# A change to a kernel

A Trainium2 kernel in Tile. Each change is traced through the code before it is run; then its result is given, and at the end why.

## The inputs

From the reference program:

~~~python
D_MODEL = 1024
BATCH = 1
SEQ = 512
DEPTH = 2
GRID_W = 64
CTX_LEN = 256
N_EVEN = (DEPTH + 1) // 2
N_ODD = DEPTH // 2
S5_WIDTH = D_MODEL // 2
S5_H = 16
S5_GROUPS = S5_WIDTH // S5_H
S5_P = 64
CONV_WIDTH = D_MODEL - S5_WIDTH
CONV_K = 31
IN_EVEN = S5_WIDTH + 2 * CONV_WIDTH
POOL_WINDOWS = (2, 4, 8, 16)
POOL_GROUPS = len(POOL_WINDOWS)
POOL_CH = D_MODEL // POOL_GROUPS
D_FF = 4 * D_MODEL
N_MOD = 6
EPS = 1e-6
DT_MIN = 1e-3
DT_MAX = 1e-1
LAMBDA_RE_MAX = -1e-4
kernel_name = 'hybrid_s5_conformer_pool_dit'
~~~

The reference program's inputs, by name, type and shape:

~~~text
x: float32 [1, 512, 1024]
c: float32 [1, 1024]
ctx: float32 [1, 256, 1024]
c_ctx: float32 [1024]
w_ada: float32 [2, 1024, 6144]
b_ada: float32 [2, 6144]
norm_mix_g: float32 [2, 1024]
norm_mlp_g: float32 [2, 1024]
w_in: float32 [1, 1024, 1536]
w_out: float32 [1, 1024, 1024]
s5_lam_re: float32 [1, 2, 32, 64]
s5_lam_im: float32 [1, 2, 32, 64]
s5_log_step: float32 [1, 2, 32]
s5_b_re: float32 [1, 2, 32, 64, 16]
s5_b_im: float32 [1, 2, 32, 64, 16]
s5_c_re: float32 [1, 2, 32, 16, 64]
s5_c_im: float32 [1, 2, 32, 16, 64]
s5_d: float32 [1, 512]
s5_w_glu: float32 [1, 512, 512]
conv_w: float32 [1, 31, 512]
conv_b: float32 [1, 512]
conv_ln_g: float32 [1, 512]
conv_ln_b: float32 [1, 512]
pool_w: float32 [1, 4, 256, 256]
pool_b: float32 [1, 4, 256]
pool_scale: float32 [1, 1024]
mlp_w1: float32 [2, 1024, 4096]
mlp_w2: float32 [2, 4096, 1024]
final_g: float32 [1024]
~~~

## The kernel

This version passes the check below. Parts that the changes do not touch are left out, as marked.

~~~python
import math
import numpy as np
import concourse.bass as bass
import concourse.tile as tile
from concourse import mybir
F32 = mybir.dt.float32
F32R = mybir.dt.float32r
I32 = mybir.dt.int32
AF = mybir.ActivationFunctionType
OP = mybir.AluOpType
PSUM = bass.MemoryType.PSUM
DRAM = bass.MemoryType.DRAM
D = 1024
L = 512
LC = 256
KT = 8
NG = 32
PH = 16
T = 8
NCH = L // T
NCC = LC // T
NJ = NCH + NCC
FF = 4096
EPS = 1e-6
CONVK = 31
WINS = (2, 4, 8, 16)
NLEV = 8
GQ = 4
NST = NG // GQ
VP = L + 31
X4 = L + 28
SLOT = 544
RING0 = (3, 2, 2)
RING1 = (4, 3, 3)
NTMP = 6
FILL = ("v0", "c0", "v1 v2", "c1 v3", "a2", "c2 a2", "a2", "a3 c3 a3", "")
NREST = (1, 1, 1, 1, 2, 2, 2, 2)
NB = 16
LB = 5
CORD = ((), (), (0,), (1,), (2, 3), (4, 5), (6,), (7,))
SLOTS = dict(e=7, g=4, cv=3)
HALF = (slice(0, L // 2), slice(L // 2, L))
POOLSRC = (slice(0, 264), slice(264, L))
# ... lines 44 to 49 left out
GELU_C = 2.0 * math.sqrt(2.0 / math.pi)
SM = {}
_o = 0
for _n, _w in (("c", 16), ("bada", 96), ("g", 40), ("posr", 32), ("posc", 256), ("cw", 128), ("cv", 12),
               ("pb", 8), ("psc", 8), ("cnt", 32)):
    SM[_n] = (_o, _w)
    _o += _w
SMW = _o
def body(tc, I, out, dbg=None):
    nc = tc.nc
    V, S, G, PE = nc.vector, nc.scalar, nc.gpsimd, nc.tensor
    dma = nc.sync.dma_start
    def tt(e, o, a, b, op):
        e.tensor_tensor(o, a, b, op=op)
    def mul(e, o, a, b):
        e.tensor_tensor(o, a, b, op=OP.mult)
    def add(e, o, a, b):
        e.tensor_tensor(o, a, b, op=OP.add)
    def sub(e, o, a, b):
        e.tensor_tensor(o, a, b, op=OP.subtract)
    def ts(o, a, s1, op0, s2=None, op1=None):
        if s2 is None:
            V.tensor_scalar(o, a, s1, None, op0=op0)
        else:
            V.tensor_scalar(o, a, s1, s2, op0=op0, op1=op1)
    def stt(o, a, s, b, op0, op1):
        V.scalar_tensor_tensor(o, a, s, b, op0=op0, op1=op1)
    def f(ap):
        return ap.bitcast(F32)
    def copy(e, o, a):
        if e is S:
            S.activation(o, a, AF.Copy)
        else:
            e.tensor_copy(o, a)
    def split(o_h, o_l, src, eh, el):
        copy(eh, o_h, src)
        sub(el, o_l, src, f(o_h))
    def mm3(ps, wh, wl, xh, xl, first, last):
        PE.matmul(ps, wh, xh, start=first, stop=False)
        PE.matmul(ps, wh, xl, start=False, stop=False)
        PE.matmul(ps, wl, xh, start=False, stop=last)
    with tc.tile_pool(name="persist", bufs=1) as P, tc.tile_pool(name="ps", bufs=1, space=PSUM) as PS:
        nh = P.tile([128, KT, L], F32R, name="nh")
        nl = P.tile([128, KT, L], F32R, name="nl")
        sm = P.tile([128, SMW], F32, name="sm")
        ident = P.tile([128, 128], F32, name="ident")
        ones = P.tile([128, 128], F32, name="ones")
        mod = P.tile([128, 2, 6, KT], F32, name="mod")
        def smv(n):
            o, w = SM[n]
            return sm[:, o:o + w]
# ... lines 101 to 103 left out
        def rsqrt_small(ps_ap, m, n, scale):
            x = P.tile([128, 4], F32, name="rs_x", tag="rs_x", bufs=2)[:m, :n]
            yi = P.tile([128, 4], I32, name="rs_y", tag="rs_y", bufs=2)[:m, :n]
            t = P.tile([128, 4], F32, name="rs_t", tag="rs_t", bufs=2)[:m, :n]
            y = f(yi)
            ts(x, ps_ap, scale, OP.mult, EPS, OP.add)
            ts(yi, x.bitcast(I32), -0.5, OP.mult, 1597463007.0, OP.add)
            for _ in range(3):
                mul(V, t, y, y)
                stt(t, x, -0.5, t, OP.mult, OP.mult)
                stt(y, t, 1.5, y, OP.add, OP.mult)
            return y
        def blocks(ntok):
            nj = -(-ntok // 128)
            while ntok % nj:
                nj += 1
            return nj, ntok // nj
        def bcast_rsqrt(sums, ntok, dim):
            nj, m = blocks(ntok)
            ps = bank("ps_ms", "m")
            for j in range(nj):
                for i, sq in enumerate(sums):
                    PE.matmul(ps[:m, j:j + 1], sq[:, j * m:(j + 1) * m], ones[:, 0:1], start=i == 0,
                              stop=i == len(sums) - 1)
            y = rsqrt_small(ps[:m, :nj], m, nj, 1.0 / dim)
            dg = tmp("dg")[:m, 0:ntok]
            mul(V, dg.rearrange("p (a b) -> p a b", a=nj), ident[:m, None, :m].to_broadcast([m, nj, m]),
                y[:, :, None].to_broadcast([m, nj, m]))
            pr = bank("ps_r", "m")
            PE.matmul(pr[:, :ntok], ones[:m], dg, start=True, stop=True)
            return pr[:, :ntok]
        def bank(nm, tag):
            return PS.tile([128, 512], F32, name=nm, tag=tag, bufs=dict(s=4, c=2, m=1, n=1)[tag])
        def tmp(nm, n=512, dt=F32):
            return P.tile([128, 512], dt, name=nm, tag="t", bufs=NTMP)[:, :n]
        def htile(nm, shape):
            return P.tile(shape, F32, name=nm, tag="H", bufs=1)
# ... lines 141 to 143 left out
        G.affine_select(out=ident, in_=ident, compare_op=OP.not_equal, fill=1.0, base=0,
                        pattern=[[-1, 128]], channel_multiplier=1)
        class Ring:
            def __init__(self, pool, bufs):
                self.pool, self.bufs = pool, bufs
            def raw(self, src, shape):
                w = self.pool.tile([128] + list(shape), F32, name="wraw", tag="wraw", bufs=self.bufs[0])
                dma(w, src)
                return w
            def get(self, src, shape, eh=S, el=V):
                w = self.raw(src, shape)
                wh = self.pool.tile([128] + list(shape), F32R, name="whi", tag="whi", bufs=self.bufs[1])
                wl = self.pool.tile([128] + list(shape), F32R, name="wlo", tag="wlo", bufs=self.bufs[2])
                split(wh, wl, w, eh, el)
                return wh, wl
        posr = smv("posr").rearrange("p (d r) -> p d r", d=4)
        posc = smv("posc").rearrange("p (d r) -> p d r", d=4)
        def load_x(t):
            for d0 in range(0, KT, 2):
                dma(t[:, d0:d0 + 2], I["xT"][:, d0:d0 + 2])
        def add_pos(e, t, d):
            hv = t[:, d].rearrange("p (r c) -> p r c", r=8)
            pe = posr[:, d, :, None] if d < 4 else posc[:, d - 4, None, :]
            add(e, hv, hv, pe.to_broadcast([128, 8, 64]))
        def sumsq(h, tk):
            n = tk.stop - tk.start
            acc = tmp("acc", n)
            for d in range(KT):
                if d == 0:
                    S.activation(acc, h[:, d, tk], AF.Square)
                else:
                    q = tmp("sq", n)
                    S.activation(q, h[:, d, tk], AF.Square)
                    add(V, acc, acc, q)
            return acc
        def norm_mod(h, tk, a, b):
            acc = sumsq(h, tk)
            n = tk.stop - tk.start
            R = bcast_rsqrt([acc], n, D)
            for d in range(KT):
                t = tmp("tn", n)
                mul(V, t, h[:, d, tk], R)
                yield d, t, a(d), b(d)
        def mlp_norm(h, l, tk):
            for d, t, a, b in norm_mod(h, tk, lambda d: mod[:, l, 4, d:d + 1], lambda d: mod[:, l, 3, d:d + 1]):
                S.activation(t, t, AF.Identity, bias=b, scale=a)
                split(nh[:, d, tk], nl[:, d, tk], t, V, G)
        def mixer0(P0):
            ring = Ring(P0, RING0)
            PG = P0.tile([128, 2, NG, T], F32, name="PG")
            PO = P0.tile([128, 2, NG, T], F32, name="PO")
            ph = P0.tile([128, 2, NLEV, NG], F32, name="ph")
            R8 = P0.tile([128, NG], F32, name="R8")
            EB = P0.tile([128, 2, NG, NB], F32, name="EB")
            Bb = P0.tile([128, 2, NG, PH], F32, name="Bb")
            Cc = P0.tile([128, 2, NG, PH], F32, name="Cc")
            dsk = P0.tile([PH, NG], F32, name="dsk")
            S2 = P0.tile([128, KT, 32], F32, name="S2")
            sel = P0.tile([128, 32], F32, name="sel")
            def w4(nm, tag, dt=F32, n=512):
                w = SLOT if tag == "cv" else 512
                return P0.tile([128, w], dt, name=nm, tag=tag, bufs=SLOTS[tag])[:, :n]
            lre = P0.tile([128, NG], F32, name="lre")
            lim = P0.tile([128, NG], F32, name="lim")
            lst = P0.tile([128, NG], F32, name="lst")
            dma(lst, I["lst"])
            dma(lre, I["lam"][:, 0])
            x0 = htile("x0", [128, KT, L])
            load_x(x0)
            ctx = P0.tile([128, KT, LC], F32, name="ctx", tag="A")
            G.memset(S2, 0.0)
            cs = P0.tile([128, 2, KT], F32, name="cs")
            cT = smv("c").rearrange("p (v k) -> p v k", v=2)
            S.activation(cs, cT, AF.Sigmoid)
            mul(V, S2[:, :, 0:2].rearrange("p k v -> p v k"), cT, cs)
            V.tensor_reduce(sel, ident.rearrange("p (j r) -> p r j", j=4), axis=mybir.AxisListType.X, op=OP.add)
            def ada_half(src):
                r = []
                for i in range(2):
                    w = w4("wah", "g")
                    dma(w.rearrange("p (k m) -> p k m", m=128), src[:, 4 * i:4 * i + 4])
                    r += [w[:, k * 128:k * 128 + 128] for k in range(4)]
                return r
            def ada_full(src):
                w = ring.raw(src, [KT, 128])
                return [w[:, k] for k in range(KT)]
            def ada_pe(srcs, ld, tag="n"):
                n = len(srcs)
                ws = [l(src) for l, src in zip(ld, srcs)]
                def go():
                    ps = bank("ps_ada", tag)
                    for i, w in enumerate(ws):
                        for kt in (0, 2, 4, 6, 1, 3, 5, 7):
                            j = kt // 2
                            PE.matmul(ps[32 * j:32 * j + 32, i * 128:i * 128 + 128], S2[:, kt, :], w[kt],
                                      start=kt % 2 == 0, stop=kt % 2 == 1, tile_position=(0, 32 * j))
                    a = P0.tile([128, 256], F32, name="ada", tag="ada", bufs=1)[:, :n * 128]
                    copy(S, a, ps[:, 0:n * 128])
                    p2 = ps[:, 256:256 + 2 * n]
                    for i in range(n):
                        PE.matmul(p2[:, 2 * i:2 * i + 2], a[:, i * 128:i * 128 + 128], sel[:, 0:2], start=True, stop=True)
                    return p2.rearrange("p (m v) -> p m v", v=2)
                return go
            scr = P0.tile([128, NG * 128], F32, name="scr", tag="U")
            used = [0]
            def small(n=NG, dt=F32):
                r = scr[:, used[0]:used[0] + n]
                used[0] += n
                return r.bitcast(dt) if dt is not F32 else r
            sx = P0.tile([128, 2, L], F32, name="sx", tag="ysb")
            Rs = [small(L), small(LC)]
            def norm_x():
                for d in range(KT):
                    add_pos(EPOS[d], x0, d)
                    if d < 2:
                        S.activation(sx[:, d], x0[:, d], AF.Square)
                    else:
                        q = w4("sq", "cv")
                        S.activation(q, x0[:, d], AF.Square)
                        add(V, sx[:, d % 2], sx[:, d % 2], q)
                copy(S, Rs[0], bcast_rsqrt([sx[:, 0], sx[:, 1]], L, D))
            def norm_c():
                qs = []
                for d in range(0, KT, 2):
                    q = w4("sq", "cv")
                    S.activation(q.rearrange("p (a b) -> p a b", a=2), ctx[:, d:d + 2], AF.Square)
                    if qs:
                        add(G, qs[0], qs[0], q)
                    qs.append(q)
                copy(S, Rs[1], bcast_rsqrt([qs[0][:, 0:LC], qs[0][:, LC:2 * LC]], LC, D))
            Br_, Bi_ = (P0.tile([128, NG * PH], F32, name="Bx", tag="K2", bufs=2) for _ in range(2))
            ux = [bank("ux", "s") for _ in range(4)]
            uc = [bank("uc", "c") for _ in range(2)]
            ab = P0.tile([128, KT, 2, 2], F32, name="ab")
            adas, wus = {}, {}
# ... lines 279 to 291 left out
            def u_ada(d):
                p2 = adas[d]()
                bd = bada[:, 0].rearrange("p (m d) -> p m d", d=KT)[:, 0:2, d, None].to_broadcast([128, 2, 2])
                add(V, ab[:, d], p2, bd)
                ts(ab[:, d, 1], ab[:, d, 1], 1.0, OP.add, gv[:, 0, d:d + 1], OP.mult)
            whl = {}
            def u_mod(src, R, n, d, v, oh, ol):
                t = tmp("tn", n)
                mul(V, t, src, R)
                t2 = tmp("tm", n)
                S.activation(t2.rearrange("p (k c) -> p k c", k=T), t.rearrange("p (c k) -> p k c", k=T),
                             AF.Identity, bias=ab[:, d, 0, v:v + 1], scale=ab[:, d, 1, v:v + 1])
                split(oh, ol, t2, V, G)
            def u_mm(xh, xl, d, dst):
                wh, wl = whl[d]
                for i, ps in enumerate(dst):
                    ks = slice(128 * i, 128 * i + 128)
                    PE.matmul(ps, xh[:, ks], wh, start=d == 0, stop=False)
                    PE.matmul(ps, xh[:, ks], wl, start=False, stop=False)
                    PE.matmul(ps, xl[:, ks], wh, start=False, stop=d == KT - 1)
            def w_step(d):
                whl[d] = w4("wuh", "e", F32R), w4("wul", "e", F32R)
                split(*whl[d], wus[d], S, V)
            def x_step(d):
                u_mod(x0[:, d], Rs[0], L, d, 0, nh[:, d], nl[:, d])
                u_mm(nh[:, d], nl[:, d], d, ux)
            def c_step(d):
                c2 = w4("c2", "cv", F32R)
                ch, cl = c2[:, 0:LC], c2[:, LC:2 * LC]
                u_mod(ctx[:, d], Rs[1], LC, d, 1, ch, cl)
                u_mm(ch, cl, d, uc)
            def expm(x, n, e_out, em_out):
# ... lines 324 to 333 left out
                s = f(ki)
                if e_out is not None:
                    stt(e_out, p, 1.0, s, OP.add, OP.mult)
                if em_out is not None:
                    ts(em_out, s, -1.0, OP.add)
                    mul(V, p, p, s)
                    add(V, em_out, em_out, p)
            def cmul(e, orr, oi, ar, ai, br, bi, t):
                mul(e[0], orr, ar, br)
                mul(e[1], t, ai, bi)
                sub(e[2], orr, orr, t)
                mul(e[3], oi, ar, bi)
                mul(e[4], t, ai, br)
                add(e[5], oi, oi, t)
            dt_, a2, ea, em = small(), small(2 * NG), small(2 * NG), small(2 * NG)
            PW = small(2 * (T + 1) * NG).rearrange("p (r k q) -> p r k q", r=2, q=NG)
            def discretise():
                ts(lre, lre, -1e-4, OP.min)
                expm(lst, NG, dt_, None)
                mul(V, a2[:, 0:NG], lre, dt_)
                ts(a2[:, NG:2 * NG], a2[:, 0:NG], float(T), OP.mult)
                expm(a2, 2 * NG, ea, em)
                V.tensor_copy(R8, ea[:, NG:2 * NG])
                NA = 2 * NG
# ... lines 358 to 387 left out
                mul(V, lmi, ea[:, 0:NG], ph[:, 1, 0])
                mul(V, PW[:, 0, 1], ea[:, 0:NG], ph[:, 0, 0])
                n = 1
                tpw = small(4 * NG)
                while n < T:
                    pr, pi = (PW[:, x, n][:, None, :].to_broadcast([128, n, NG]) for x in (0, 1))
                    cmul([V] * 6, PW[:, 0, n + 1:2 * n + 1], PW[:, 1, n + 1:2 * n + 1], PW[:, 0, 1:n + 1],
                         PW[:, 1, 1:n + 1], pr, pi, tpw[:, :n * NG].rearrange("p (a b) -> p a b", a=n))
                    n *= 2
                den, t1, cfr, cfi = small(), small(), small(), small()
                mul(V, den, lre, lre)
                mul(V, t1, lim, lim)
                add(V, den, den, t1)
                V.reciprocal(den, den)
                mul(V, cfr, lmr, lre)
                mul(V, t1, lmi, lim)
                add(V, cfr, cfr, t1)
                mul(V, cfr, cfr, den)
                mul(V, cfi, lmi, lre)
                mul(V, t1, lmr, lim)
                sub(V, cfi, cfi, t1)
                mul(V, cfi, cfi, den)
                for ri in range(2):
                    copy(S, PG[64:128, ri], PW[64:128, ri, 7::-1, :].rearrange("p a b -> p b a"))
                    copy(S, PG[0:64, ri], PW[0:64, ri, 0:8, :].rearrange("p a b -> p b a"))
                    copy(S, PO[0:64, ri], PW[0:64, ri, 1:9, :].rearrange("p a b -> p b a"))
                    copy(S, PO[64:128, ri], PW[64:128, ri, 8:0:-1, :].rearrange("p a b -> p b a"))
                return cfr, cfi
            def discretise_b(cfr, cfi):
                def bc(ap):
                    return ap[:, :, None].to_broadcast([128, NG, PH])
                def gh(t):
                    return t.rearrange("p (g h) -> p g h", g=NG)
                t = gh(w4("tb", "cv")[:, :512])
                cmul(E_B, Bb[:, 0], Bb[:, 1], gh(Br_), gh(Bi_), bc(cfr), bc(cfi), t)
            def phases():
                te = small(NG * NB // 2)
                G.memset(EB[:, 0, :, 0:1], 1.0)
                G.memset(EB[:, 1, :, 0:1], 0.0)
                n, lv = 1, 1
                while n < NB:
                    pr, pi = (ph[:, x, lv, :, None].to_broadcast([128, NG, n]) for x in (0, 1))
                    cmul(E_EB, EB[:, 0, :, n:2 * n], EB[:, 1, :, n:2 * n], EB[:, 0, :, 0:n], EB[:, 1, :, 0:n], pr, pi,
                         te[:, 0:NG * n].rearrange("p (q m) -> p q m", q=NG))
                    n *= 2
                    lv += 1
            def step_params(st):
                qs = slice(GQ * st, GQ * st + GQ)
                Or = P0.tile([128, GQ, T + 2, PH], F32, name="Or", tag="Or", bufs=2)
                Oi = P0.tile([128, GQ, T + 2, PH], F32, name="Oi", tag="Oi", bufs=2)
                def pk(ap):
                    return ap[:, qs, :, None].to_broadcast([128, GQ, T, PH])
                def hk(ap):
                    return ap[:, qs, None, :].to_broadcast([128, GQ, T, PH])
                def v4(t):
                    return t.rearrange("p (q k h) -> p q k h", q=GQ, k=T)
                gr = w4("gr", "g")
                gi = w4("gi", "g")
                t = v4(w4("tg", "g"))
                cmul(E_G[st], v4(gr), v4(gi), pk(PG[:, 0]), pk(PG[:, 1]), hk(Bb[:, 0]), hk(Bb[:, 1]), t)
                GT = P0.tile([128, GQ, 2, 128], F32, name="GT", tag="GT", bufs=1)
                for qp in range(GQ // 2):
                    ps = bank("ps_g", "m")
                    for q2 in range(2):
                        for ri in range(2):
                            qq = qp * 2 + q2
                            PE.transpose(ps[:, (q2 * 2 + ri) * 128:(q2 * 2 + ri + 1) * 128],
                                         (gr, gi)[ri][:, qq * 128:(qq + 1) * 128], ident)
                    copy(S, GT[:, qp * 2:qp * 2 + 2].rearrange("p a b c -> p (a b c)"), ps)
                Er = P0.tile([128, GQ, NJ], F32, name="Er", tag="Er", bufs=2)
                Ei = P0.tile([128, GQ, NJ], F32, name="Ei", tag="Ei", bufs=2)
                te = w4("te", "g")
                copy(S, Er[:, :, 0:NB], EB[:, 0, qs])
                copy(S, Ei[:, :, 0:NB], EB[:, 1, qs])
                n, lv = NB, LB
                while n < NJ:
                    m = min(n, NJ - n)
                    pr, pi = (ph[:, x, lv, qs][:, :, None].to_broadcast([128, GQ, m]) for x in (0, 1))
                    cmul(E_E[st], Er[:, :, n:n + m], Ei[:, :, n:n + m], Er[:, :, 0:m], Ei[:, :, 0:m], pr, pi,
                         te[:, 0:GQ * m].rearrange("p (q m) -> p q m", q=GQ))
                    n += m
                    lv += 1
                Rt = P0.tile([128, GQ, NJ], F32, name="Rt", tag="Rt", bufs=1)
                G.memset(Rt[:, :, 0:1], 0.0)
                copy(S, Rt[:, :, 1:NJ], R8[:, qs][:, :, None].to_broadcast([128, GQ, NJ - 1]))
                t = v4(w4("to", "g"))
                om = slice(1, T + 1)
                cmul(E_O[st], Or[:, :, om], Oi[:, :, om], pk(PO[:, 0]), pk(PO[:, 1]), hk(Cc[:, 0]), hk(Cc[:, 1]), t)
                S.activation(Oi[:, :, om], Oi[:, :, om], AF.Copy, scale=-1.0)
                for lo, x in ((0, 0), (64, T + 1)):
                    copy(S, Or[lo:lo + 64, :, x], Cc[lo:lo + 64, 0, qs])
                    S.activation(Oi[lo:lo + 64, :, x], Cc[lo:lo + 64, 1, qs], AF.Copy, scale=-1.0)
                kf, kb = bank("ps_k", "m"), bank("ps_k", "n")
                for qq in range(GQ):
                    q = GQ * st + qq
                    for lo, ps, t0 in ((0, kf, 0), (64, kb, 2)):
                        for ri, Ox in ((0, Or), (1, Oi)):
                            PE.matmul(ps[32 * qq:32 * qq + PH, 0:T * PH],
                                      Bb[lo:lo + 64, ri, q],
                                      Ox[lo:lo + 64, qq, t0:t0 + T].rearrange("p a b -> p (a b)"), start=ri == 0,
                                      stop=ri == 1, tile_position=(lo, 32 * qq))
                n = (T - 1) * PH
                stage = P0.tile([PH, GQ, 15 * PH], F32, name="stage", tag="stage", bufs=1)
                for qq in range(GQ):
                    r = slice(32 * qq, 32 * qq + PH)
                    copy(S, stage[:, qq, 0:n], kb[r, 0:n])
                    copy(S, stage[:, qq, n:], kf[r, 0:T * PH])
                    q = GQ * st + qq
                    stt(stage[:, qq, n:n + PH], ident[0:PH, 0:PH], dsk[:, q:q + 1], stage[:, qq, n:n + PH], OP.mult, OP.add)
                    add(V, stage[:, qq, n:n + PH], stage[:, qq, n:n + PH], kb[r, n:n + PH])
                Kt = P0.tile([128, GQ * T * PH], F32, name="Kt", tag="K2", bufs=2).rearrange("p (q m) -> p q m", q=GQ)
                for k in range(T):
                    dma(Kt[16 * k:16 * k + 16], stage[:, :, PH * k:PH * k + T * PH])
                return dict(Or=Or, Oi=Oi, Kt=Kt, GT=GT, Er=Er, Ei=Ei, Rt=Rt)
            def step_main(st, W, ysb):
                q0 = GQ * st
                vs = []
                for ri in range(2):
                    ps = bank("ps_v", "s")
                    for qq in range(GQ):
                        o = ps[:, qq * NJ:(qq + 1) * NJ]
                        g = W["GT"][:, qq, ri]
                        PE.matmul(o[0:64], g[:, 0:64], U[:, q0 + qq, 0:NJ], start=True, stop=True, tile_position=(0, 0))
                        PE.matmul(o[64:128], g[:, 64:128], U[:, q0 + qq, 127:31:-1], start=True, stop=True,
                                  tile_position=(0, 64))
                    vs.append(ps[:, 0:GQ * NJ].rearrange("p (q j) -> p q j", q=GQ))
                def wj(nm, n=NJ):
                    return w4(nm, "e")[:, 0:GQ * n].rearrange("p (q j) -> p q j", q=GQ)
                rr, ri_, tv, tw = wj("rr"), wj("ri"), wj("tv"), wj("tw")
                mul(V, rr, vs[0], W["Er"])
                mul(V, tv, vs[1], W["Ei"])
                add(E_RA[0], rr, rr, tv)
                mul(V, ri_, vs[1], W["Er"])
                mul(V, tw, vs[0], W["Ei"])
                sub(E_RA[1], ri_, ri_, tw)
                def fl(x):
                    return x.rearrange("p q j -> p (q j)")
                V.tensor_tensor_scan(fl(rr), fl(W["Rt"]), fl(rr), initial=0.0, op0=OP.mult, op1=OP.add)
                V.tensor_tensor_scan(fl(ri_), fl(W["Rt"]), fl(ri_), initial=0.0, op0=OP.mult, op1=OP.add)
                js = slice(NCC - 1, NJ - 1)
                sc = []
                for a, b, op, eh in (("Er", "Ei", OP.subtract, E_UA[0]), ("Ei", "Er", OP.add, E_UA[1])):
                    x, y, s_ = wj("ua", NCH), wj("ub", NCH), wj("sc", NCH)
                    mul(E_UM[0], x, W[a][:, :, js], rr[:, :, js])
                    mul(E_UM[1], y, W[b][:, :, js], ri_[:, :, js])
                    tt(eh, s_[0:64], x[0:64], y[0:64], op)
                    tt(eh, s_[64:128, :, NCH - 1::-1], x[64:128], y[64:128], op)
                    sc.append(s_)
                ps = bank("ps_y", "s")
                for i in range(GQ // 2):
                    for x in range(3):
                        for gh in range(2):
                            qq = i * 2 + gh
                            lh = (U[:, q0 + qq, NCC:NJ], sc[0][:, qq], sc[1][:, qq])[x]
                            rh = (W["Kt"][:, qq], W["Or"][:, qq, 1:T + 1].rearrange("p a b -> p (a b)"),
                                  W["Oi"][:, qq, 1:T + 1].rearrange("p a b -> p (a b)"))[x]
                            PE.matmul(ps[64 * gh:64 * gh + 64, i * 128:(i + 1) * 128], lh, rh, start=x == 0,
                                      stop=x == 2, tile_position=(0, 64 * gh))
                ni = GQ // 2
                i0 = (st % (NST // 2)) * ni
                S.activation(ysb[:, :, i0:i0 + ni].rearrange("p k i h -> p i k h"),
                             ps[:, 0:ni * 128].rearrange("p (i k h) -> p i k h", i=ni, k=T), AF.Copy)
            def y_out(bb, ysb):
                xs = [w4("yx", "e"), w4("yx", "e")]
                for k4 in range(2):
                    ps = bank("ps_t", "m")
                    for k in range(4):
                        PE.transpose(ps[:, k * 128:(k + 1) * 128],
                                     ysb[:, k4 * 4 + k].rearrange("p i h -> p (i h)"), ident)
                    for gh in range(2):
                        dst = xs[gh].rearrange("p (c k) -> p k c", k=T)[:, k4 * 4:k4 * 4 + 4]
                        src = ps.rearrange("p (k g c) -> p g k c", k=4, g=2)[:, gh]
                        copy(S, dst, src)
                for gh in range(2):
                    x = xs[gh]
                    t = tmp("ge")
                    S.activation(t, x, AF.Square)
                    ts(t, t, 0.044715, OP.mult, 1.0, OP.add)
                    mul(V, t, t, x)
                    S.activation(t, t, AF.Sigmoid, scale=GELU_C)
                    mul(V, t, t, x)
                    b = 2 * bb + gh
                    split(nh[:, b], nl[:, b], t, V, G)
            def vgt(j):
                pss = []
                for m in range(2):
                    wh, wl = ring.get(I["win_vg"][2 * j + m], [KT, 128], el=E_WL)
                    ps = bank("ps_vg", "c")
                    for kt in range(KT):
                        mm3(ps, wh[:, kt], wl[:, kt], nh[:, kt], nl[:, kt], kt == 0, kt == KT - 1)
                    pss.append(ps)
                sg = w4("sg", "cv")
                S.activation(sg, pss[0], AF.Sigmoid)
                vp = w4("vpad", "cv", n=VP)
                G.memset(vp[:, 0:15], 0.0)
                G.memset(vp[:, L + 15:VP], 0.0)
                mul(V, vp[:, 15:15 + L].rearrange("p (c k) -> p k c", k=T),
                    pss[1].rearrange("p (k c) -> p k c", k=T), sg.rearrange("p (k c) -> p k c", k=T))
                return vp
            def conv(j, vp):
                for cg in range(4):
                    for tap in range(4):
                        dma(x4[32 * tap:32 * tap + 32, cg], vp[32 * cg:32 * cg + 32, tap:tap + X4])
                ps = bank("ps_cv", "c")
                for tg in range(8):
                    for cg in range(4):
                        PE.matmul(ps[32 * cg:32 * cg + 32], CW[:, j, cg, tg], x4[:, cg, 4 * tg:4 * tg + L],
                                  start=tg == 0, stop=tg == 7, tile_position=(0, 32 * cg))
                c = cvt[:, 4 * X4 + j * L:4 * X4 + (j + 1) * L]
                S.activation(c, ps, AF.Identity, bias=cv[:, 0, j:j + 1])
                return c
            def conv_norm(cacc):
                s, t = w4("ln1", "e"), w4("ln2", "e")
                add(G, s, cacc[0], cacc[1])
                add(G, t, cacc[2], cacc[3])
                add(G, s, s, t)
                pm = bank("ps_mu", "n")
                PE.matmul(pm, ones, s, start=True, stop=True)
                mu = w4("mu", "e")
                S.activation(mu, pm, AF.Copy, scale=1.0 / 512)
                for j in range(4):
                    sub(E_LN[j], cacc[j], cacc[j], mu)
                s2 = w4("ln3", "e")
                for j in range(4):
                    if j == 0:
                        S.activation(s2, cacc[j], AF.Square)
                    else:
                        t = w4("ln4", "e")
                        S.activation(t, cacc[j], AF.Square)
                        add(V, s2, s2, t)
                R = bcast_rsqrt([s2], L, 512)
                for j in range(4):
                    xn = cacc[j]
                    mul(V, xn, xn, R)
                    t = w4("ln5", "e")
                    S.activation(t, xn, AF.Sigmoid, bias=cv[:, 2, j:j + 1], scale=cv[:, 1, j:j + 1])
                    S.activation(xn, xn, AF.Identity, bias=cv[:, 2, j:j + 1], scale=cv[:, 1, j:j + 1])
                    mul(V, xn, xn, t)
                    split(nh[:, 4 + j], nl[:, 4 + j], xn, V, G)
            QS = []
            u_load(0)
            u_ada(0)
            norm_x()
            u_load(1)
            w_step(0)
            x_step(0)
            u_ada(1)
            norm_c()
            cf = None
            for d in range(1, KT):
                if d + 1 < KT:
                    u_load(d + 1)
                if 1 < d < KT:
                    u_ada(d)
                w_step(d)
                for i in CORD[d]:
                    c_step(i)
                if d < KT:
                    x_step(d)
                if d == 2:
                    cf = discretise()
                if d == 3:
                    phases()
                    discretise_b(*cf)
            Z = P0.tile([96, NG, T, PH], F32, name="Z", tag="A")
            U = P0.tile([128, NG, 128], F32, name="U", tag="U")
            for i, ps in enumerate(ux):
                for k2 in range(2):
                    copy((V, S)[k2], Z[0:64, :, T - 1 - 2 * i - k2, :],
                         ps[64 * k2:64 * k2 + 64].rearrange("p (g h) -> p g h", g=NG))
            for i, ps in enumerate(uc):
                for k2 in range(4):
                    copy((V, S)[k2 % 2], Z[64:96, :, T - 1 - 4 * i - k2, :],
                         ps[32 * k2:32 * k2 + 32].rearrange("p (g h) -> p g h", g=NG))
            for g5 in range(0, NG, 4):
                ps = bank("ps_u", "smsmsmsm"[g5 // 4])
                for g in range(4):
                    PE.transpose(ps[:, g * 96:(g + 1) * 96], Z[:, g5 + g].rearrange("p k h -> p (k h)"),
                                 ident[0:96, 0:96])
                pv = ps[:, 0:384].rearrange("p (g j) -> p g j", g=4)
                us = U[:, g5:g5 + 4]
                copy(S, us[:, :, NCC:128], pv)
                copy(V, us[:, :, 0:NCC], pv[:, :, NCH:NJ])
            CW = htile("CW", [128, 4, 4, 8, 32])
            cvt = P0.tile([128, 4 * X4 + 4 * L], F32, name="cvt", tag="A")
            x4 = cvt[:, 0:4 * X4].rearrange("p (c t) -> p c t", c=4)
            cw = smv("cw").rearrange("p (j x) -> p j x", j=4)
            for j in range(4):
                mul(G, CW[:, j].rearrange("p a b c -> p (a b) c"), cw[:, j, :, None].to_broadcast([128, 32, 32]),
                    sel[:, None, :].to_broadcast([128, 32, 32]))
            def ada_rest(m, d):
                p2 = ada_pe([I["wada0b"][m - 2, d], I["wada0b"][m - 2, d + 1]], (ada_full, ada_full), "c")()
                add(V, mod[:, 0, m, d:d + 2], p2[:, :, 0], bada[:, 0, m * KT + d:m * KT + d + 2])
            rest = [(m, d) for m in (2, 3, 4) for d in range(0, KT, 2)]
            cacc = []
            vps = []
            def fill(what):
                for x in what.split():
                    if x[0] == "v":
                        vps.append(vgt(int(x[1])))
                    elif x[0] == "c":
                        cacc.append(conv(int(x[1]), vps[int(x[1])]))
                    else:
                        for _ in range(int(x[1])):
                            ada_rest(*rest.pop(0))
            for st in range(2):
                QS.append(step_params(st))
            for st in range(NST):
                if st % (NST // 2) == 0:
                    ysb = P0.tile([128, T, 8, PH], F32, name="ysb", tag="ysb", bufs=1)
                step_main(st, QS[st], ysb)
                if st + 2 < NST:
                    QS.append(step_params(st + 2))
                fill(FILL[st])
                if st % (NST // 2) == NST // 2 - 1:
                    y_out(st // (NST // 2), ysb)
            fill(FILL[NST])
            ts(mod[:, 0, 4], mod[:, 0, 4], 1.0, OP.add)
            mul(V, mod[:, 0, 4], mod[:, 0, 4], gv[:, 1])
            conv_norm(cacc)
            glu = []
            for j in range(4):
                wh, wl = ring.get(I["wglu"][j], [4, 128])
                ps = bank("ps_gl", "c")
                for kt in range(4):
                    mm3(ps, wh[:, kt], wl[:, kt], nh[:, kt], nl[:, kt], kt == 0, kt == 3)
                sg = w4("glu", "e")
                S.activation(sg, ps, AF.Sigmoid)
                glu.append(sg)
            for j in range(4):
                y = tmp("yg")
                add(V, y, f(nh[:, j]), f(nl[:, j]))
                mul(V, y, y, glu[j])
                split(nh[:, j], nl[:, j], y, V, G)
            h = htile("h", [128, KT, L])
            load_x(h)
            for d in range(KT):
                add_pos(G, h, d)
            for tk in HALF:
                n = tk.stop - tk.start
                for d in range(KT):
                    ps = bank("ps_o", "sc"[d % 2])[:, :n]
                    for part in (1, 0):
                        wh, wl = ring.get(I["wout"][d, part], [4, 128])
                        for kt in range(4):
                            x = 4 * part + kt
                            mm3(ps, wh[:, kt], wl[:, kt], nh[:, x, tk], nl[:, x, tk],
                                part == 1 and kt == 0, part == 0 and kt == 3)
                    stt(h[:, d, tk], ps, mod[:, 0, 2, d:d + 1], h[:, d, tk], OP.mult, OP.add)
                if tk is HALF[0]:
                    mlp_norm(h, 0, tk)
            return h
        with tc.tile_pool(name="pre", bufs=1) as P0:
            EPOS = (V, V, V, G, V, V, V, G)
            E_G = [[V] * 6] * NST
            E_E = [[V] * 6] * NST
            E_O = [[G] * 6] * NST
            E_RA = [V, G]
            E_B = [G] * 6
            E_EB = [V] * 6
            E_PH = [V] * 6
            E_UM = [V, V]
            E_UA = [G, G]
            E_WL = V
            E_LN = [V, V, V, V]
            h = mixer0(P0)
        if dbg is not None and "dbg_h0" in dbg:
            dma(dbg["dbg_h0"], h)
        if dbg is not None and "stop0" in dbg:
            return
        with tc.tile_pool(name="main", bufs=1, reuse_waits="tile") as M:
            crow = M.tile([128, D], F32, name="crow", tag="junk")
            csil = M.tile([128, D], F32, name="csil")
            ring = Ring(M, RING1)
            jobs = []
            def ada_dve(l, m, d, idx):
                w = ring.raw(I["wadaT"][idx], [D])
                junk = M.tile([128, D], F32, name="junk", tag="junk", bufs=1)
                r = M.tile([128, 1], F32, name="adr", tag="adr", bufs=4)
                V.scalar_tensor_tensor(junk, w, 1.0, csil, op0=OP.mult, op1=OP.mult, accum_out=r)
                ts(mod[:, l, m, d:d + 1], r, bada[:, l, m * KT + d:m * KT + d + 1], OP.add)
            def run_jobs(n):
                for _ in range(n):
                    if jobs:
                        jobs.pop(0)()
            def big(nm, shape, dt=F32R):
                return M.tile([128, 8 * 528], dt, name=nm, tag=nm[:2], bufs=2)[:, 0:math.prod(shape)].rearrange(
                    "p (%s) -> p %s" % ((" ".join("abcdef"[:len(shape)]),) * 2),
                    **dict(zip("abcdef", shape)))
            hid = {}
            def up(l, q, tk=slice(0, L)):
# ... lines 779 to 782 left out
                for i in range(8):
                    wh, wl = ring.get(I["w1"][l, q * 8 + i], [KT, 128])
                    ps = bank("ps_1", "sc"[i % 2])[:, :n]
                    for kt in range(KT):
                        mm3(ps, wh[:, kt], wl[:, kt], nh[:, kt, tk], nl[:, kt, tk], kt == 0, kt == KT - 1)
                    t = M.tile([128, 512], F32, name="rl", tag="rl", bufs=3)[:, :n]
# ... lines 789 to 792 left out
            def down(l, q, tk=slice(0, L)):
                n = tk.stop - tk.start
                hh, hl = hid[q]
                for d in range(KT):
                    wh, wl = ring.get(I["w2"][l, q, d], [8, 128])
                    ps = bank("ps_2", "sc"[d % 2])[:, :n]
                    for i in range(8):
                        mm3(ps, wh[:, i], wl[:, i], hh[:, i, tk], hl[:, i, tk], i == 0, i == 7)
                    stt(h[:, d, tk], ps, mod[:, l, 5, d:d + 1], h[:, d, tk], OP.mult, OP.add)
                    run_jobs(1)
            def mlp_mid(l):
                hidden_order = ((up, 1), (down, 0), (up, 2), (down, 1), (up, 3), (down, 2))
                for fn, q in hidden_order:
                    fn(l, q)
                    if fn is down:
                        del hid[q]
            def fin_sc(l, m, gi):
                ts(mod[:, l, m], mod[:, l, m], 1.0, OP.add)
                mul(V, mod[:, l, m], mod[:, l, m], gv[:, gi])
            gs = M.tile([128, 2, KT], F32, name="gs")
            def fin_pool():
                mul(V, gs[:, 0], mod[:, 1, 2], smv("psc"))
                mul(V, gs[:, 1], gs[:, 0], smv("pb"))
            mlp_norm(h, 0, HALF[1])
            up(0, 0, HALF[0])
            up(0, 0, HALF[1])
            dma(crow, I["crow"].to_broadcast([128, D]))
            S.activation(csil, crow, AF.Sigmoid)
            mul(V, csil, csil, crow)
# ... lines 822 to 834 left out
            def pool_half(src_tk, tk):
                n = tk.stop - tk.start
                for d, t, a, b in norm_mod(h, src_tk, lambda d: mod[:, 1, 1, d:d + 1], lambda d: mod[:, 1, 0, d:d + 1]):
# ... lines 838 to 846 left out
                    while w < win:
                        width -= w
                        nxt = M.tile([128, 272], F32, name="xs", tag="xs", bufs=4)[:, :width]
# ... lines 850 to 854 left out
                    stt(y, cur, 1.0 / win, x0, OP.mult, OP.subtract)
                    ne, o = (left, 0) if tk.start == 0 else (right, n - right)
                    if ne:
                        tm = M.tile([128, 8], F32, name="pe", tag="pe", bufs=2)[:, :ne]
                        mul(V, tm, cur[:, o:o + ne], edge(gi, 0 if tk.start == 0 else 1, ne, cnt))
                        sub(V, y[:, o:o + ne], tm, x0[:, o:o + ne])
                    split(nh[:, d, tk], nl[:, d, tk], y, V, G)
                for gi in range(4):
                    wh, wl = pw[:, 0, gi], pw[:, 1, gi]
                    for m in range(2):
                        d = 2 * gi + m
                        ps = bank("ps_p", "mn"[d % 2])[:, :n]
                        for k2 in range(2):
                            mm3(ps, wh[:, m, k2], wl[:, m, k2], nh[:, 2 * gi + k2, tk], nl[:, 2 * gi + k2, tk],
                                k2 == 0, k2 == 1)
                        stt(h[:, d, tk], ps, gs[:, 0, d:d + 1], h[:, d, tk], OP.mult, OP.add)
            E_P = [V] * KT
# ... lines 872 to 881 left out
            for tk in HALF:
# ... lines 883 to 885 left out
                R = bcast_rsqrt([acc], n, D)
# ... lines 887 to 890 left out
EDGE = {0: (0, 0, 0), 1: (1, 3, 0), 2: (4, 8, 0), 3: (11, 19, 0)}
def edge(gi, side, n, cnt):
    base = EDGE[gi][side]
    return cnt[:, base:base + n]
def edge_table():
    tab = np.zeros(32, np.float32)
    for gi, win in enumerate(WINS):
        left = win // 2
        right = win - 1 - left
        for t in range(left):
            tab[EDGE[gi][0] + t] = 1.0 / (min(t + right, L - 1) - max(t - left, 0) + 1)
        for i in range(right):
            t = L - right + i
            tab[EDGE[gi][1] + i] = 1.0 / (min(t + right, L - 1) - max(t - left, 0) + 1)
    return tab
def pos_tables():
    quarter = D // 4
    omega = (1.0 / (10000.0 ** (np.arange(quarter, dtype=np.float32) / quarter))).astype(np.float32)
    def emb(n):
        ang = np.arange(n, dtype=np.float32)[:, None] * omega[None, :]
        e = np.concatenate([np.sin(ang), np.cos(ang)], axis=-1).astype(np.float32)
        return np.ascontiguousarray(e.T.reshape(4, 128, n).transpose(1, 0, 2)).reshape(128, 4 * n)
    return emb(8), emb(64)
def layout(inp):
    a = {k: np.asarray(v) for k, v in inp.items()}
    X = {}
    def feat(v):
        return v.reshape(-1, 128).T
# ... lines 919 to 922 left out
    parts = {
# ... lines 924 to 927 left out
        "posr": posr, "posc": posc,
        "cw": np.pad(a["conv_w"][0], ((0, 1), (0, 0))).reshape(8, 4, 4, 4, 32).transpose(1, 4, 2, 3, 0).reshape(128, 128),
        "cv": np.concatenate([feat(a["conv_b"][0]), feat(a["conv_ln_g"][0]), feat(a["conv_ln_b"][0])], axis=1),
        "pb": feat(a["pool_b"][0].reshape(-1)), "psc": feat(a["pool_scale"][0]),
        "cnt": np.broadcast_to(edge_table()[None], (128, 32)),
    }
    X["sm"] = np.concatenate([parts[n] for n in SM], axis=1)
# ... lines 935 to 940 left out
    win = a["w_in"][0]
    wu = win[:, :512].reshape(KT, 128, NG, PH)[:, :, perm]
    X["win_u"] = wu.reshape(KT, 128, 512)
    wv = win[:, 512:].reshape(KT, 128, 2, 4, 128)
# ... lines 945 to 947 left out
    def lanes(v):
        return v[0][:, perm].transpose(0, 2, 1).reshape(128, NG)
    X["lam"] = np.stack([lanes(a["s5_lam_re"]), lanes(a["s5_lam_im"])], axis=1)
    ls = a["s5_log_step"][0][:, perm]
    X["lst"] = np.broadcast_to(ls[:, None, :], (2, 64, NG)).reshape(128, NG)
    def bl(v):
        return v[0][:, perm].transpose(0, 2, 1, 3).reshape(128, NG * PH)
    def cl(v):
        return v[0][:, perm].transpose(0, 3, 1, 2).reshape(128, NG, PH)
    X["B"] = np.stack([bl(a["s5_b_re"]), bl(a["s5_b_im"])], axis=1)
    X["C"] = np.stack([cl(a["s5_c_re"]), cl(a["s5_c_im"])], axis=1)
    dg = a["s5_d"][0].reshape(NG, PH)[perm]
    X["dsk"] = dg.T
    X["pw"] = a["pool_w"][0].reshape(4, 2, 128, 2, 128).transpose(0, 2, 3, 1, 4)
# ... lines 962 to 964 left out
def kernel(**inputs):
# ... lines 966 to 969 left out
    X = layout(inputs)
    arrays, aps = {}, {}
    for name, v in X.items():
        arrays[f"in_{name}"] = v
        aps[name] = nc.dram_tensor(f"in_{name}", v.shape, mybir.dt.from_np(v.dtype), kind="ExternalInput").ap()
    o = nc.dram_tensor("out_0", (128, KT, L), F32, kind="ExternalOutput").ap()
# ... lines 976 to 981 left out
~~~

## The check

Each version is built for the chip and then run in the instruction-level simulator with its race detector on. The run must end, and the outputs must be finite and agree with the reference within bounds. A version can fail by a data race, a semaphore race, a deadlock, NaN or inf, wrong values, a read of memory that it has not written, or a refusal by the build. The simulator fills memory that was never written with NaN and refuses most reads of bytes that still belong to an earlier tile. Tile gives a tile its slot at its first write; tiles of one tag take their slots in the order in which the code first writes them, while other ready work may be reordered; a deadlock over slots is found when the kernel is built. The race detector takes semaphore waits and drains, with what follows from them, as order. Queue order serves between TensorE's matmuls and transposes, except in the row-tile case below; on another engine it does not order a compute instruction's write after an earlier compute instruction's read, whatever the distance. It also counts as data races, when nothing orders them, two engines on one PSUM bank and 32-partition quadrant, reads included; two matmuls from different row tiles of one tiling mode into one bank and quadrant; and two Pool instructions in which different Q7 cores both read or both write the same 16 partitions, the cores being counted from each operand's start partition. A wait on an engine's compute instruction covers its earlier compute instructions. Most reads of SBUF or PSUM bytes last written under another tensor's name are refused, padding included.

## Change 1, to the kernel above

~~~diff
--- before.py
+++ after.py
@@ -433,8 +433,13 @@
                     lv += 1
             def step_params(st):
                 qs = slice(GQ * st, GQ * st + GQ)
-                Or = P0.tile([128, GQ, T + 2, PH], F32, name="Or", tag="Or", bufs=2)
-                Oi = P0.tile([128, GQ, T + 2, PH], F32, name="Oi", tag="Oi", bufs=2)
+                if st % 3 == 2:
+                    Or, Oi = (hslice(2 * CWN + i * OW, OW).rearrange("p (q t h) -> p q t h", q=GQ, t=T + 2) for i in range(2))
+                    Kt = hslice(2 * CWN + 2 * OW, GQ * T * PH)
+                else:
+                    Or, Oi = (P0.tile([128, GQ, T + 2, PH], F32, name=n, tag=n, bufs=2) for n in ("Or", "Oi"))
+                    Kt = P0.tile([128, GQ * T * PH], F32, name="Kt", tag="K2", bufs=2)
+                Kt = Kt.rearrange("p (q m) -> p q m", q=GQ)
                 def pk(ap):
                     return ap[:, qs, :, None].to_broadcast([128, GQ, T, PH])
                 def hk(ap):
@@ -495,7 +500,6 @@
                     q = GQ * st + qq
                     stt(stage[:, qq, n:n + PH], ident[0:PH, 0:PH], dsk[:, q:q + 1], stage[:, qq, n:n + PH], OP.mult, OP.add)
                     add(V, stage[:, qq, n:n + PH], stage[:, qq, n:n + PH], kb[r, n:n + PH])
-                Kt = P0.tile([128, GQ * T * PH], F32, name="Kt", tag="K2", bufs=2).rearrange("p (q m) -> p q m", q=GQ)
                 for k in range(T):
                     dma(Kt[16 * k:16 * k + 16], stage[:, :, PH * k:PH * k + T * PH])
                 return dict(Or=Or, Oi=Oi, Kt=Kt, GT=GT, Er=Er, Ei=Ei, Rt=Rt)
@@ -588,10 +592,13 @@
                 for cg in range(4):
                     for tap in range(4):
                         dma(x4[32 * tap:32 * tap + 32, cg], vp[32 * cg:32 * cg + 32, tap:tap + X4])
+                CW = hslice(j % 2 * CWN, CWN).rearrange("p (a b c) -> p a b c", a=4, b=8)
+                mul(G, CW.rearrange("p a b c -> p (a b) c"), cw[:, j, :, None].to_broadcast([128, 32, 32]),
+                    sel[:, None, :].to_broadcast([128, 32, 32]))
                 ps = bank("ps_cv", "c")
                 for tg in range(8):
                     for cg in range(4):
-                        PE.matmul(ps[32 * cg:32 * cg + 32], CW[:, j, cg, tg], x4[:, cg, 4 * tg:4 * tg + L],
+                        PE.matmul(ps[32 * cg:32 * cg + 32], CW[:, cg, tg], x4[:, cg, 4 * tg:4 * tg + L],
                                   start=tg == 0, stop=tg == 7, tile_position=(0, 32 * cg))
                 c = cvt[:, 4 * X4 + j * L:4 * X4 + (j + 1) * L]
                 S.activation(c, ps, AF.Identity, bias=cv[:, 0, j:j + 1])
@@ -668,13 +675,14 @@
                 us = U[:, g5:g5 + 4]
                 copy(S, us[:, :, NCC:128], pv)
                 copy(V, us[:, :, 0:NCC], pv[:, :, NCH:NJ])
-            CW = htile("CW", [128, 4, 4, 8, 32])
+            hx = htile("hx", [128, KT * L])
+            CWN = 4 * 8 * 32
+            OW = GQ * (T + 2) * PH
+            def hslice(o, n):
+                return hx[:, o:o + n]
             cvt = P0.tile([128, 4 * X4 + 4 * L], F32, name="cvt", tag="A")
             x4 = cvt[:, 0:4 * X4].rearrange("p (c t) -> p c t", c=4)
             cw = smv("cw").rearrange("p (j x) -> p j x", j=4)
-            for j in range(4):
-                mul(G, CW[:, j].rearrange("p a b c -> p (a b) c"), cw[:, j, :, None].to_broadcast([128, 32, 32]),
-                    sel[:, None, :].to_broadcast([128, 32, 32]))
             def ada_rest(m, d):
                 p2 = ada_pe([I["wada0b"][m - 2, d], I["wada0b"][m - 2, d + 1]], (ada_full, ada_full), "c")()
                 add(V, mod[:, 0, m, d:d + 2], p2[:, :, 0], bada[:, 0, m * KT + d:m * KT + d + 2])
@@ -690,14 +698,14 @@
                     else:
                         for _ in range(int(x[1])):
                             ada_rest(*rest.pop(0))
-            for st in range(2):
+            for st in range(3):
                 QS.append(step_params(st))
             for st in range(NST):
                 if st % (NST // 2) == 0:
                     ysb = P0.tile([128, T, 8, PH], F32, name="ysb", tag="ysb", bufs=1)
                 step_main(st, QS[st], ysb)
-                if st + 2 < NST:
-                    QS.append(step_params(st + 2))
+                if st + 3 < NST:
+                    QS.append(step_params(st + 3))
                 fill(FILL[st])
                 if st % (NST // 2) == NST // 2 - 1:
                     y_out(st // (NST // 2), ysb)
~~~

### Trace

1. The diff, hunk by hunk.
 - `step_params`, top: for `st % 3 == 2` (st = 2, 5), `Or`, `Oi` and `Kt` become slices of one tile `hx`. Otherwise they keep tags "Or", "Oi" and "K2" with bufs=2.
 - `step_params`, end: the old `Kt` allocation is removed.
 - `conv`: `CW` is built per j by a Pool `mul` into `hslice(j % 2 * CWN, CWN)`. The matmul operand drops its j index.
 - Set-up: `htile("CW", ...)` becomes `htile("hx", [128, KT * L])`, with `CWN`, `OW` and `hslice`. The four up-front Pool multiplies go.
 - Main loop: lookahead rises from 2 to 3 (`range(3)`, `st + 3`). This touches the tags of `step_params`, among them "g", GT (1), Er/Ei (2), Rt (1), stage (1), banks "m" and "n".

2. Bounds of `hx`. CWN = 4·8·32 = 1024 and OW = 4·10·16 = 640. CW slices are 0..1023 and 1024..2047; `Or` is 2048..2687, `Oi` 2688..3327, `Kt` 3328..3839. The tile has 8·512 = 4096 columns, so nothing overlaps or overruns. Tag H held 4·4·8·32 = 4096 fp32 before, so its size is unchanged.

3. Are all bytes of the slices written before they are read? `Or[:, :, 1:9]` comes from `cmul`. Edge 0 is written on partitions 0..63 and edge 9 on 64..127. The matmuls read `t0` = 0 (columns 0..7) on the low half and `t0` = 2 (2..9) on the high half. `Kt` gets 8 DMAs of 16 partitions, which is 128. The views rename nothing; every writer and reader goes through `hx`. This closes.

4. Reuse inside `hx`. `step_params(5)` is traced at st = 2, after `step_main(2)` has read the st = 2 slices, so the write-after-read is tracked on the tile. `conv(2)` rewrites slice 0 after `conv(0)`'s matmuls, and the same tracking covers it. The Pool multiply has SBUF operands on all 128 partitions and is legal. `cw` and `sel` are written much earlier. `hx` follows `x0` in tag H, and the last `x_step` is traced before it. No race here.

5. Do the pool-held sets fit the new lookahead? "Or" users are st 0, 1, 3, 4, 6, 7. The tile for 3 waits for 0, for 4 waits for 1, for 6 waits for 3, and for 7 waits for 4. Each `step_main` named is traced before the corresponding `step_params`. "K2" runs Bx, Bx, 0, 1, 3, 4, 6, 7 and works the same way.

6. GT has bufs=1 and its reader is `step_main`. With lookahead 3, `step_params(n)` is traced before `step_main(n-1)` and `step_main(n-2)`. GT(n)'s first write, `copy(S, GT[...], ps)`, therefore waits for later-traced matmuls. That holds bank "m" (bufs=1) with `ps_g(n)`. Who else needs "m" in between?

7. First trips. GT(1) waits for the `ps_v` matmuls of `step_main(0)`, and GT(2) for those of `step_main(1)`. `step_main(0)` uses "s" banks, "e" tiles, GT(0), Er(0), Rt(0), Or(0) and Kt(0); none stands behind `ps_g(1)` or `ps_g(2)`. Er(2) waits for Er(0), read in `step_main(0)`. `step_main(1)` likewise needs only set 1, whose "m" users precede set 2's. Fills use "c" banks and "cv". The start drains.

8. The middle trip, st = 3, traces `step_main(3)`, `step_params(6)`, `fill("c1 v3")`, `y_out(0)`; then `step_main(4)`, `step_params(7)`, `step_main(5)`. The order of first writes by tag:
 - "m": g(5)a, g(5)b, kf(5), g(6)a, g(6)b, kf(6), then `ps_t` of `y_out(0)`.
 - "e": the two `yx` tiles of `y_out(0)`, then rr, ri, tv, tw, ua, ub, sc... of `step_main(4)`.
 - "s": `ps_v`, `ps_v`, `ps_y` of step 4, then those of step 5.

9. Can `ps_t` of `y_out(0)` be written? It stands behind g(6)a in "m". That bank is freed only when it is copied into GT(6). GT(6) needs GT(5) released, which needs both `ps_v` groups of `step_main(5)`.

10. Can `ps_v` of `step_main(5)` be written? In "s" it comes after `ps_y` of step 4. The first write of `ps_y(4)` has `lh = U[...]` and `rh = W["Kt"]`, which needs no `sc`, so by first-write order alone the bank can be taken. The slots must then be counted: v4a, v4b, y4 and v5a fill the four. v5b needs v4a's slot, released by `mul(V, rr, vs[0], W["Er"])` and `mul(V, tw, vs[0], W["Ei"])`.

11. Those multiplies first-write `rr` and `tw`, both tag "e", which come after the `yx` tiles. `yx` is first written by `copy(S, dst, src)` from `ps_t`. So v4a stays held until `ps_t` exists. v5b then has no slot, since v4b is also held by `mul(V, tv, vs[1], ...)`. GT(5) is read for ri = 1 into v5b, so it is never released.

12. The cycle: `ps_t` → bank "m" behind g(6)a → GT(6) → GT(5) → v5b → "s" slot of v4a → rr(4), tw(4) in tag "e" → `yx` → `ps_t`. Seven "e" buffers do not help, because the order of first writes holds the tiles back.

13. Does the same reasoning condemn the version before the change? There `y_out(0)` follows `step_params(5)`, so `ps_t` waits for g(5), then GT(5), then GT(4), then v4a and v4b. Those take "s" slots freed by step 3 or an earlier step and need no "e" tile and no new `ysb`. It drains, so the extra step of lookahead creates the cycle.

14. Another possible escape: could g(6)a stay unwritten while `ps_t` goes first? Tiles of one tag are first written in code order, so it cannot.

15. Weighing. The `hx` slices, bounds and edges hold. The slot cycle at `y_out(0)` is fixed by tag order and does not depend on timing. It would be found while the kernel is built, before any value exists. The forecast is a deadlock over slots.

Verdict before the run: it deadlocks (chance of passing: 6 in 100).

### Result

The version deadlocked.

~~~text
DeadlockException: Deadlock detected!
Tile h_3329 (needed by I-3330, InstDMACopy from kernel.py::163) is waiting for a slot of tag 'H' of pool 'persist' (bufs=1); all of that tag's slots are held by hx_986.
Tile Rt_1854 (needed by I-1855, InstMemset from kernel.py::476) is waiting for a slot of tag 'Rt' (without tag= or offset=, a tile's tag is its name) of pool 'pre' (bufs=1); all of that tag's slots are held by Rt_1642.
Tile Ei_2132 (needed by I-2135, InstActivation from kernel.py::81) is waiting for a slot of tag 'Ei' (without tag= or offset=, a tile's tag is its name) of pool 'pre' (bufs=2); all of that tag's slots are held by Ei_1620, Ei_1832.
Tile Er_2131 (needed by I-2134, InstActivation from kernel.py::81) is waiting for a slot of tag 'Er' (without tag= or offset=, a tile's tag is its name) of pool 'pre' (bufs=2); all of that tag's slots are held by Er_1619, Er_1831.
Tile Or_2422 (needed by I-2481, InstActivation from kernel.py::81) is waiting for a slot of tag 'Or' (without tag= or offset=, a tile's tag is its name) of pool 'pre' (bufs=2); all of that tag's slots are held by Or_1594, Or_2106.
Tile Oi_2423 (needed by I-2482, InstActivation from kernel.py::484) is waiting for a slot of tag 'Oi' (without tag= or offset=, a tile's tag is its name) of pool 'pre' (bufs=2); all of that tag's slots are held by Oi_1595, Oi_2107.
Tile ps_g_2125 (needed by I-2126, InstMatmult from kernel.py::459) is waiting for a slot of tag 'm' of pool 'ps' (bufs=1); all of that tag's slots are held by ps_g_2119.
Tile GT_2118 (needed by I-2124, InstActivation from kernel.py::81) is waiting for a slot of tag 'GT' (without tag= or offset=, a tile's tag is its name) of pool 'pre' (bufs=1); all of that tag's slots are held by GT_1818.
Tile ps_v_2589 (needed by I-2590, InstMatmult from kernel.py::514) is waiting for a slot of tag 's' of pool 'ps' (bufs=4); all of that tag's slots are held by ps_v_2364, ps_v_2373, ps_v_2580, ps_y_2408.
[cut]
~~~

## Trying a fix

Step 12's cycle is the fault: `ps_g_2119` holds "m", `GT_2118` waits for `GT_1818`, and `ps_v_2589` lacks an "s" slot. This repair is to place `ps_t` before step 6 in "m", yet must leave `y_out(0)` after `v3`, which reads `nh`. The message is cut.

~~~diff
--- before.py
+++ after.py
@@ -705,9 +705,9 @@
                     ysb = P0.tile([128, T, 8, PH], F32, name="ysb", tag="ysb", bufs=1)
                 step_main(st, QS[st], ysb)
-                if st + 3 < NST:
-                    QS.append(step_params(st + 3))
                 fill(FILL[st])
                 if st % (NST // 2) == NST // 2 - 1:
                     y_out(st // (NST // 2), ysb)
+                if st + 3 < NST:
+                    QS.append(step_params(st + 3))
             fill(FILL[NST])
             ts(mod[:, 0, 4], mod[:, 0, 4], 1.0, OP.add)
~~~

`ps_t` now waits in "m" only for set 5, whose `GT` needs both `ps_v` groups of step 4. Those need slots freed by step 3 or an earlier step, whose "e" tiles precede `yx`. Then `yx` drains and step 4 and `GT(6)` follow. The fills share no tag with `step_params`, and lookahead stays at three sets. What remains is a hidden fault in the shared `hx` tile or in space; neither shows in the printed lines. Chance of passing: 82 in 100.

The patched version passed the check.

The pass confirms that `ps_t` ahead of set 6's `ps_g` tiles in "m" breaks the cycle, and the check finds no second fault behind it. The patch cures the fault and keeps the three-set lookahead. It moves the call behind the fill in every trip, though only `y_out(0)` lies in the cycle, and it gives up the chance for set 6 to take bank "m" before `y_out(0)`; `y_out(1)` needs no mending, since no `step_params` call is left by then. The patched version was not run on a chip.

## Why change 1 failed

Tiles of one tag are first written in code order, and each slot is held until its tile's last use. This is the build's rule, so "m", with one bank, puts side work such as `ps_t` behind every tile traced before it. Before the change, `y_out(0)` came after `step_params(5)`, whose `GT` waits lead to the `ps_v` groups of step 4. Their slots are freed by step 3 or an earlier step, and none of these needs a tile written after `yx`.

On a chip. The build stops while the instructions are being ordered, so no program exists and nothing reaches a chip.

The trace in hindsight. The cause is the right one. Steps 9 to 12 decided it and hold. Step 8 has a slip that decides nothing: its list of first writes in tag "e" follows the `wj` calls, while the first writes of step 4 come in the order rr, tv, ri, tw. The `Rt`, `Er`, `Ei`, `Or`, `Oi` and `h` lines are consequences: for example Rt_1854 of step 5 waits for Rt_1642 of step 4. What steps 2 to 4 say of the `hx` slices fits the patched version's pass, since it keeps them. Step 13's account of the kernel before the change fits its pass. No deciding step rested on left-out lines.

To carry over. When a software pipeline's lookahead grows, list the first writes of each tag again, the one-slot tags first, including tiles of side work such as `y_out`, and follow each wait until it reaches a free slot or returns to its start.
